# A change to a kernel

A Trainium2 kernel in raw Bass. Each change is traced through the code before it is run; then its result is given, and at the end why.

## The inputs

From the reference program:

~~~python
D_MODEL = 1024
BATCH = 1
SEQ = 2048
DEPTH = 1
DEC_BATCH = 8
DEC_SEQ = 4
PAST_LEN = 16384
PAGE_SIZE = 128
MIX_W = D_MODEL
H_GLA = 4
DV_GLA = MIX_W // 2 // H_GLA
DK_GLA = DV_GLA // 2
GLA_RANK = 16
GLA_TAU = 16.0
H_GDN = 4
DK_GDN = MIX_W // 2 // H_GDN
DV_GDN = DK_GDN
GDN_CONV_W = 4
D_FF = ((8 * D_MODEL // 3) + 127) // 128 * 128
FFN_CONV_W = 3
CHUNK = 32
EPS = 1e-6
GLA_QK = H_GLA * DK_GLA
GLA_V = H_GLA * DV_GLA
GDN_QK = H_GDN * DK_GDN
GDN_V = H_GDN * DV_GDN
GDN_CONV_C = 2 * GDN_QK + GDN_V
IN_SIZES = [GLA_QK, GLA_QK, GLA_V, GLA_V, GLA_RANK, GDN_CONV_C, GDN_V, H_GDN, H_GDN]
N_IN = sum(IN_SIZES)
IN_IDX = list(np.cumsum(IN_SIZES)[:-1].tolist())
kernel_name = "hymba_gla_gdn_convffn_step"
_drawn_inputs = setup_inputs
def setup_inputs(seed: int = 0) -> dict:
    key = jax.random.key(seed)
    ks = jax.random.split(key, 24)
    nrm = jax.random.normal
    f32 = jnp.float32
    dt_min, dt_max = 0.001, 0.1
    dt0 = jnp.exp(jax.random.uniform(ks[13], (DEPTH, H_GDN), f32) * (np.log(dt_max) - np.log(dt_min)) + np.log(dt_min))
    return {
        "x_prompt": nrm(ks[0], (BATCH, SEQ, D_MODEL), f32),
        "x_sample": nrm(ks[1], (DEC_BATCH, DEC_SEQ, D_MODEL), f32),
        "state_gla": 0.3 * nrm(ks[2], (DEPTH, DEC_BATCH, H_GLA, DK_GLA, DV_GLA), f32),
        "state_gdn": 0.1 * nrm(ks[3], (DEPTH, DEC_BATCH, H_GDN, DK_GDN, DV_GDN), f32),
        "state_gdn_conv": nrm(ks[4], (DEPTH, DEC_BATCH, GDN_CONV_W - 1, GDN_CONV_C), f32),
        "state_ffn_conv": nrm(ks[5], (DEPTH, DEC_BATCH, FFN_CONV_W - 1, 2 * D_FF), f32),
        "norm1_g": 1.0 + 0.02 * nrm(ks[6], (DEPTH, D_MODEL), f32),
        "w_in": nrm(ks[7], (DEPTH, D_MODEL, N_IN), f32) * D_MODEL ** -0.5,
        "gla_w_a2": nrm(ks[8], (DEPTH, GLA_RANK, GLA_QK), f32) * GLA_RANK ** -0.5,
        "gla_b_a": 0.1 * nrm(ks[9], (DEPTH, GLA_QK), f32),
        "gla_norm_g": 1.0 + 0.02 * nrm(ks[10], (DEPTH, DV_GLA), f32),
        "gdn_conv_w": nrm(ks[11], (DEPTH, GDN_CONV_W, GDN_CONV_C), f32) * GDN_CONV_W ** -0.5,
        "gdn_a_log": jnp.log(jax.random.uniform(ks[12], (DEPTH, H_GDN), f32, 1.0, 16.0)),
        "gdn_dt_bias": dt0 + jnp.log(-jnp.expm1(-dt0)),
        "gdn_norm_g": 1.0 + 0.02 * nrm(ks[14], (DEPTH, DV_GDN), f32),
        "w_out": nrm(ks[15], (DEPTH, MIX_W, D_MODEL), f32) * MIX_W ** -0.5,
        "norm2_g": 1.0 + 0.02 * nrm(ks[16], (DEPTH, D_MODEL), f32),
        "w_up": nrm(ks[17], (DEPTH, D_MODEL, 2 * D_FF), f32) * D_MODEL ** -0.5,
        "ffn_conv_w": nrm(ks[18], (DEPTH, FFN_CONV_W, 2 * D_FF), f32) * FFN_CONV_W ** -0.5,
        "w_down": nrm(ks[19], (DEPTH, D_FF, D_MODEL), f32) * D_FF ** -0.5,
        "norm_f_g": 1.0 + 0.02 * nrm(ks[20], (D_MODEL,), f32),
    }
def setup_inputs(seed=0):
    import zlib
    import numpy as np
    out = dict(_drawn_inputs(seed))
    spreads = {}
    factors = {'gla_norm_g': 6.229, 'gdn_norm_g': 7.196, 'norm2_g': 2.864, 'norm_f_g': 2.95}
    for name, (base, spread) in spreads.items():
        noise = np.random.default_rng([zlib.crc32(name.encode()), seed]).standard_normal(out[name].shape)
        drawn = base * np.exp(spread * noise) if base else spread * noise
        out[name] = __import__('jax').numpy.asarray(drawn.astype(out[name].dtype))
    for name, factor in factors.items():
        out[name] = (out[name] * factor).astype(out[name].dtype)
    return out
~~~

## The kernel

This version passes the check below. Parts that the changes do not touch are left out, as marked.

~~~python
# ... lines 1 to 6 stand in the diff
I32 = mybir.dt.int32
ALU = mybir.AluOpType
ACT = mybir.ActivationFunctionType
AX_X = mybir.AxisListType.X
D = 1024
T = 2048
NB, TS = 8, 4
S = NB * TS
# ... lines 15 to 17 left out
H = 4
# ... lines 19 to 25 left out
GW = NIN // GROUPS
O_QA, O_VA, O_GA, O_LOW, O_QKV, O_Z, O_BETA, O_DEC = 0, 512, 1024, 1536, 1552, 3088, 3600, 3604
EPS = 1e-6
ABS_BITS = 0x7FFFFFFF
SPANS = [64, 32, 16, 8, 4, 2, 1]
NL = len(SPANS)
SAMPLE_LEVELS = [NL - 2, NL - 1]
# ... lines 33 to 39 stand in the diff
UB = 5
UW = ALL // UB
YT = TILES + 1
A_MQ_GLA, A_MK_GDN, A_TAPS, A_WU, A_X = 9216, 10240, 10752, 11588, 14080
# ... lines 44 to 51 left out
def mixers(nc, arena, s_states_out, x_prompt, x_sample, x_t, state_gla, state_gdn, state_conv, norm1_g, w_in, w_a2, b_a,
           gla_g, conv_w, a_log, dt_bias, gdn_g, w_out, norm2_g, resid, hn_t,
           gla_p, gdn_p, conv_p, gla_s, gdn_s, conv_s, w_up, ffn_taps):
    with ExitStack() as ctx:
        def sb(name, shape, dt=F32):
            return ctx.enter_context(nc.sbuf_tensor(name, shape, dt))
        bank = [ctx.enter_context(nc.psum_tensor(f"mixer_bank{i}", [C, 512], F32)) for i in range(8)]
        w = arena[:, :].rearrange("p (k n) -> p k n", k=KT)
        ident = sb("ident", [C, C])
        ones = sb("ones", [C, C])
        level = sb("level", [C, NL, C])
# ... lines 63 to 93 left out
        qka = sb("qka", [C, 4, C])
# ... lines 95 to 98 left out
        ke = ex
        qe = sb("qe", [C, NL, 2, C])
# ... lines 101 to 104 left out
        at = sb("at", [C, 2, 2, C])
# ... lines 106 to 125 left out
        xi, xit = (shared(qe_, i) for i in range(2))
        pp = (shared(qe_, 2), shared(ex_, 2))
# ... lines 128 to 153 left out
        def sem(name):
            taken.append(ctx.enter_context(nc.semaphore(name)))
            return taken[-1]
# ... lines 157 to 199 left out
        s_qe_made = sem("qe_made")
        s_at_done = sem("at_done")
        s_at_level = sem("at_level")
# ... lines 203 to 229 left out
        s_qk_done = sem("qk_done")
        s_ab_made = sem("ab_made")
        s_ltm_made = sem("ltm_made")
        s_pp_cleared = sem("pp_cleared")
# ... lines 234 to 239 stand in the diff
        s_og_done = sem("og_done")
        s_sg_done = sem("sg_done")
        s_sg_new = sem("sg_new")
        s_wt_done = sem("wt_done")
# ... lines 244 to 283 left out
        s_held = sem("held")
        block = ctx.enter_context(nc.Block())
        def heads(b):
            return bank[b][:, :].rearrange("p (h i) -> p h i", h=H)
        def ring(g):
            return 1 if g == 0 else g % 2
        def blocks(v, l, r):
            span = SPANS[l]
            if len(v.shape) == 2:
                return v.rearrange("p (b r i) -> p b r i", r=2, i=span)[:, :, r, :]
            return v.rearrange("p g (b r i) -> p g b r i", r=2, i=span)[:, :, :, r, :]
# ... lines 295 to 300 stand in the diff
        def _(sp):
            x_columns = x_t.rearrange("(k p) n -> p k n", p=C)
            sp.dma_start(xc[:, :, :], x_columns[:, :, 0:C]).then_inc(s_xc_loaded, 16)
            sp.dma_start(xt[:, :], x_prompt[0:C, :]).then_inc(s_x_loaded, 16)
            def w_group(g):
                cols = slice(g * GW, (g + 1) * GW)
                sp.dma_start(w[:, :, cols], w_in.rearrange("(k p) n -> p k n", p=C)[:, :, cols])\
# ... lines 308 to 319 left out
            for p in range(3):
                cols = slice(p * 512, p * 512 + 512)
                sp.dma_start(taps[p][0:4, :], conv_w[:, cols]).then_inc(s_taps_loaded, 16)
                sp.dma_start(taps[p][4:28, :], state_conv[:, cols]).then_inc(s_taps_loaded, 16)
# ... lines 324 to 329 left out
            def wo_chunks(j, last):
                for i in range(4, last):
                    sp.wait_ge(s_wo_used, 16 * j + i - 3)
                    wo_chunk(j, i)
            def out_stores(t, rows, columns, n, reload):
# ... lines 335 to 339 left out
                sp.sem_inc(s_held, 1)
# ... lines 341 to 353 left out
            with sp.Fori(1, TILES - 2) as t:
                before = sp.snap(t - 1)
# ... lines 356 to 359 left out
                sp.sem_inc(s_held, 1)
# ... lines 361 to 401 left out
            for g in range(2):
                for half, part, slot in X_PARTS:
                    c0 = 2 * N0 * g + N0 * part
# ... lines 405 to 429 left out
        def _(gp):
            gp.memset(ident[:, :], 0.0).then_inc(s_ident_made, 1)
# ... lines 432 to 444 left out
            for l, span in enumerate(SPANS):
                v = level[:, l, :].rearrange("p (b r i) -> p b r i", r=2, i=span)[:, :, 1, :]
# ... lines 447 to 449 left out
            def within(v, pattern, row, length, low):
                steps = pattern if low else [[-p, n] for p, n in pattern]
                return gp.affine_select(out=v, in_=v, compare_op=ALU.is_ge, fill=0.0,
                                        base=0 if low else length - 1, pattern=steps,
                                        channel_multiplier=row if low else -row)
            for low in (True, False):
# ... lines 456 to 458 left out
                for l, span in enumerate(SPANS):
                    v = level[:, l, :].rearrange("p (b r i) -> p b r i", r=2, i=span)[:, :, 1, :]
                    x = within(v, [[-2 * span, C // (2 * span)], [0, span]], 1, span, low)
# ... lines 462 to 464 left out
            gp.tensor_tensor(incl_s[:, :], ident[0:S, 0:S], level[0:S, la_, 0:S], ALU.add)\
# ... lines 466 to 471 left out
            def mixer(t, n, sample, out):
                N = S if sample else C
                levels = SAMPLE_LEVELS if sample else range(NL)
# ... lines 475 to 477 left out
                gp.sem_inc(s_held, 1)
# ... lines 479 to 484 left out
                gp.tensor_tensor(ug[0:N, :, 0:N], m[0:N, 0:N].unsqueeze(1).to_broadcast([N, H, N]),
                                 gg[0:N, :].unsqueeze(2).to_broadcast([N, H, N]), ALU.mult)\
                    .then_inc(s_ug_made, 1)
                inv = list(reversed(levels))
                base = NL * t
                for a, l in enumerate(inv):
                    gp.wait_ge(s_lt_made, n)
                    gp.wait_ge(s_p_done, base + a)
# ... lines 493 to 502 stand in the diff
            gp.wait_ge(s_proj_done, GROUPS * (TILES + 1))
            gp.memset(hs_gla[:, :, :, :], 0.0).then_inc(s_hs_cleared, 1)
            mixer(TILES, TILES + 1, True, True)
# ... lines 506 to 516 left out
        def _(pe):
            def project(m, part, N):
# ... lines 519 to 521 left out
                if quarter == 0:
                    if g in (1, 3):
                        pe.wait_ge(s_proj_out, GROUPS * (m - 1) + g - g // 2)
                    elif g == 2 and (not isinstance(m, int) or m >= 3):
                        pe.wait_ge(s_out_out, 2 * m - 4)
                    elif g >= 4:
# ... lines 528 to 530 left out
                for k in range(quarter * KT // 4, (quarter + 1) * KT // 4):
                    x = pe.matmul(bank[ring(g)][0:N, 0:GW], hnt[:, k, 0:N], w[:, k, g * GW:(g + 1) * GW],
# ... lines 533 to 535 left out
            def project_out(t, part, N, banks_free):
# ... lines 537 to 542 left out
                for k in range(quarter * KT // 4, (quarter + 1) * KT // 4):
                    i = 8 * e + k
                    pe.wait_ge(s_wo_loaded[i % 4], 64 * (t - 1) + 16 * (i // 4 + 1))
                    pe.matmul(bank[0][0:N, :], mixt[k // H][:, k % H, 0:N], wo[i % 4][:, :],
# ... lines 547 to 553 left out
            def turn_heads(t, N):
# ... lines 555 to 557 left out
                for g in range(4):
                    x = pe.transpose(heads(2)[:, g, 0:N], proj[0:N, g * C:(g + 1) * C], ident[0:N, 0:N])
# ... lines 560 to 562 left out
                pe.transpose(bank[6][0:RANK, 0:N], proj[0:N, O_LOW:O_LOW + RANK], ident[0:N, 0:N])\
                    .then_inc(s_turned, 1)
            def mixer(t, n, sample, fill, turn_y, following):
                N = S if sample else C
                levels = list(SAMPLE_LEVELS if sample else range(NL))
# ... lines 568 to 570 left out
                for p in range(3):
                    if p == 2:
                        pe.wait_ge(s_mix_out, 2 * t)
                    for g in range(4):
                        c0 = O_QKV + (4 * p + g) * C
                        x = pe.transpose(heads(3 + p)[:, g, 0:N], proj[0:N, c0:c0 + C], ident[0:N, 0:N])
# ... lines 577 to 582 left out
                fill(0, 2)
                pe.wait_ge(s_g_made, n)
                pe.matmul(bank[6][0:N, 128:128 + H], (incl_s if sample else incl)[0:N, 0:N], gg[0:N, :],
                          start=True, stop=True)
                pe.matmul(bank[6][0:N, 132:132 + H], (seq_s if sample else ones)[0:N, 0:N], gg[0:N, :],
                          start=True, stop=True).then_inc(s_gcum_done, 1)
                fill(2, 4)
# ... lines 590 to 595 left out
                else:
                    x = pe.matmul(bank[2][:, :], ones[:, :], ug[:, :, :].rearrange("p h i -> p (h i)"),
                                  start=True, stop=True)
                x.then_inc(s_grow_done, 1)
                fill(4, 9)
                half = (len(levels) + 1) // 2
                pe.wait_ge(s_qe_made, 2 * t + 1)
# ... lines 603 to 625 stand in the diff
                        for h in range(H):
                            x = pe.matmul(heads(3 + p)[:, h, 0:N], ones[:, :], th_s[:, 4 * p + h, :],
                                          start=True, stop=True)
                    else:
                        x = pe.matmul(bank[3 + p][:, :], ones[:, :],
# ... lines 631 to 633 left out
                fill(18, 20)
                pe.wait_ge(s_gcol_out, n)
                for g in range(2):
                    x = pe.transpose(bank[6][0:N, 256 + g * C:256 + (g + 1) * C], kl[:, g, 0:N], ident[:, :])
                x.then_inc(s_kl_turned, 1)
                pe.wait_ge(s_norm_ln, n)
                for h in range(H):
                    x = pe.transpose(heads(4)[0:N, h, :], cv[:, 8 + h, 0:N], ident[:, :])
                x.then_inc(s_v_turned, 1)
                def gla_out():
                    pe.wait_ge(s_va_copied, n)
                    pe.wait_ge(s_at_level, (NL + 1) * t + len(levels) + 1)
# ... lines 646 to 651 left out
                    for h in range(H):
                        pe.matmul(heads(6)[0:N, h, :], at[0:N, h % 2, h // 2, 0:N], va[0:N, h, :],
# ... lines 654 to 664 left out
                fill(20, 21)
                pe.wait_ge(s_qk_normed, n)
                for h in range(H):
                    x = pe.transpose(heads(3)[0:N, h, :], cv[:, 4 + h, 0:N], ident[:, :])
# ... lines 669 to 677 left out
                fill(21, 22)
# ... lines 679 to 690 left out
                def turn_mixed(g):
# ... lines 692 to 694 left out
                    for h in range(H):
                        x = pe.transpose(heads(7 - 2 * g)[:, h, 0:N], osq[g][0:N, h, :], ident[0:N, 0:N])
                    x.then_inc(s_mix_turned, 1)
                for a, l in enumerate(reversed(levels)):
                    new = pp[a % 2]
                    if a == 5:
                        turn_mixed(0)
                    pe.wait_ge(s_ltm_made, NL * t + a + 1)
                    pe.wait_ge(s_xi_new, (NL - 1) * t + a)
                    for h in range(H):
                        if a:
                            x = pe.matmul(packed(heads(5)[0:N, h, 0:N // 2], l), ltm[0:N, h, 0:N],
                                          blocks(xi[0:N, h, 0:N], l, 0), start=True, stop=True)
# ... lines 708 to 726 stand in the diff
                            x = pe.transpose(heads(4)[0:N, h, 0:N], new[0:N, h, 0:N], ident[0:N, 0:N])
                    x.then_inc(s_dx_done, 1)
                    fill(22 + 2 * a if a == 1 and not sample else 23 + 2 * a, 24 + 2 * a)
                if sample:
                    turn_mixed(0)
                inv_done = NL * t + len(levels)
                pe.wait_ge(s_xit_new, inv_done)
                for h in range(H):
                    x = pe.matmul(heads(5)[:, h, 0:N], kb[0:N, h, :], xit[0:N, h, 0:N], start=True, stop=True)
                x.then_inc(s_wt_done, 1)
                fill(36, 37)
# ... lines 738 to 744 left out
                for h in range(H):
                    pe.matmul(heads(2)[0:N, h, :], xit[0:N, h, 0:N], vb[0:N, h, :], start=True, stop=False)
# ... lines 747 to 754 left out
                fill(37, 38)
                pe.wait_ge(s_xi_new, (NL - 1) * t + len(levels) - 1)
# ... lines 757 to 823 left out
            def fills(t, m, banks_free):
                def fill(i, j):
                    for part in range(i, j):
                        if part < 16 and part % 2 == 0:
                            if t is not None:
                                project_out(t, part // 2, C, banks_free)
                        elif m is not None:
                            project(m, part // 2 if part < 16 else part - 8, C)
# ... lines 832 to 857 left out
        def _(act):
# ... lines 859 to 892 left out
            def mixer(t, n, sample, out, fill, front):
                N = S if sample else C
                levels = list(SAMPLE_LEVELS if sample else range(NL))
                act.wait_ge(s_turned, 5 * t + 2)
                act.wait_ge(s_a_done, t)
                act.copy(lowt[:, 0:N], bank[6][0:RANK, 0:N]).then_inc(s_low_out, 1)
# ... lines 899 to 924 left out
                act.wait_ge(s_at_done, ROUNDS * t)
                act.wait_ge(s_qe_made, 2 * t)
                act.mul(qka[:, 0:2, 0:N], heads(2)[:, 0:2, 0:N], DKA ** -0.5)
                act.copy(qka[:, 2:4, 0:N], heads(2)[:, 2:4, 0:N]).then_inc(s_qka_out, 1)
# ... lines 929 to 984 left out
                act.copy(ked[0:N, :], bank[6][0:N, 256:512]).then_inc(s_ked_out, 1)
# ... lines 986 to 1048 left out
            def fills(n, m):
                def fill(g):
                    if g == 0:
                        act.wait_ge(s_turned, 5 * n)
                    if g == 1:
                        act.wait_ge(s_va_copied, n)
                    if g == 2:
                        act.wait_ge(s_gates_silu, 2 * n)
                    if g == 7:
                        act.wait_ge(s_d_rel, n)
                        act.wait_ge(s_gates_tanh, 3 * n)
                    evacuate(m, g, C)
# ... lines 1061 to 1077 left out
        def _(dve):
            def front_out(m, N):
                dve.wait_ge(s_xc_loaded, 16 * m)
                dve.wait_ge(s_proj_done, GROUPS * (m - 1))
                dve.tensor_tensor(hnt[:, :, 0:N], xc[:, :, 0:N], g1[:, :].unsqueeze(2).to_broadcast([C, KT, N]),
                                  ALU.mult).then_inc(s_hn_out, 1)
            def evacuate_out(t, e, N):
# ... lines 1085 to 1088 left out
                dve.sem_inc(s_held, 1)
                cols = slice(e * 512, e * 512 + 512)
                dve.tensor_tensor(yo[0:N, cols], bank[0][0:N, :], xr[0:N, cols], ALU.add).then_inc(s_out_out, 1)
            def keep_y(t, N):
                dve.wait_ge(s_y_turned, t)
                dve.wait_ge(s_resid_stored, 16 * t)
                for b in range(2):
                    x = dve.tensor_tensor(hs[:, 4 * b:4 * b + 4, 0:N], heads(b)[:, :, 0:N],
                                          g2[:, 4 * b:4 * b + 4].unsqueeze(2).to_broadcast([C, 4, N]), ALU.mult)
                x.then_inc(s_hs_made, 1)
            def mixer(t, n, sample, out, front):
                N = S if sample else C
                levels = list(SAMPLE_LEVELS if sample else range(NL))
# ... lines 1102 to 1104 left out
                dve.sem_inc(s_held, 1)
                dve.tensor_tensor(drel[0:N, :], proj[0:N, O_DEC:O_DEC + H], dtb[0:N, :], ALU.add)\
                    .then_inc(s_d_rel, 1)
                dve.wait_ge(s_d_rel, n)
                dve.tensor_scalar(dabs[0:N, :].bitcast(I32), drel[0:N, :].bitcast(I32), ABS_BITS, None,
# ... lines 1110 to 1128 stand in the diff
                        dve.wait_ge(s_tap, 4 * t + tap)
                    for c in range(CT):
                        if sample:
                            src = cx[:, c, 0:NB * 7].rearrange("p (b i) -> p b i", b=NB)[:, :, tap:tap + TS]
# ... lines 1133 to 1169 left out
                for l in levels + [E_LAST]:
                    span = SPANS[l] if l < NL else (TS if sample else C)
                    width = 2 * span if l < NL else span
                    b = bcum[:, :, 0:N].rearrange("p g (b i) -> p g b i", i=width)
                    dve.tensor_tensor(ex[:, l, :, 0:N].rearrange("p g (b i) -> p g b i", i=width), b,
                                      b[:, :, :, span - 1:span].to_broadcast([C, 2, N // width, width]),
# ... lines 1176 to 1178 left out
                if sample:
                    for l in levels + [E_LAST, E_ZERO]:
# ... lines 1181 to 1190 left out
                dve.wait_ge(s_p_out, NL * t)
# ... lines 1192 to 1196 left out
                dve.tensor_copy(gcol[0:N, :], bank[6][0:N, 128:132])
                dve.tensor_copy(gend[0:N, :], bank[6][0:N, 132:136]).then_inc(s_gcol_out, 1)
# ... lines 1199 to 1203 left out
                half = (len(levels) + 1) // 2
                for some in (levels[:half], levels[half:]):
                    for l in some:
                        dve.tensor_tensor(blocks(qe[:, l, :, 0:N], l, 1), blocks(qka[:, 0:2, 0:N], l, 1),
                                          blocks(ex[:, l, :, 0:N], l, 1), ALU.mult)
                        x = dve.tensor_tensor(blocks(ke[:, l, :, 0:N], l, 0), blocks(qka[:, 2:4, 0:N], l, 0),
                                              blocks(ex[:, l, :, 0:N], l, 0), ALU.mult)
                    if l == levels[-1]:
                        dve.tensor_tensor(q0[:, :, 0:N], qka[:, 0:2, 0:N], ex[:, E_ZERO, :, 0:N], ALU.mult)
                        x = dve.tensor_tensor(kl[:, :, 0:N], qka[:, 2:4, 0:N], ex[:, E_LAST, :, 0:N], ALU.mult)
                    x.then_inc(s_qe_made, 1)
                for g, c0 in enumerate((O_GA, O_Z)):
                    dve.wait_ge(s_gates_tanh, 3 * t + g + 1)
                    dve.scalar_tensor_tensor(out=gate[0:N, g, :, :].rearrange("p h v -> p (h v)"),
                                             in0=gate[0:N, g, :, :].rearrange("p h v -> p (h v)"), scalar=1.0,
# ... lines 1219 to 1232 stand in the diff
                dve.wait_ge(s_conv_tanh, n)
                for p in range(3):
                    x = dve.scalar_tensor_tensor(out=cv[:, 4 * p:4 * p + 4, 0:N],
                                                 in0=tq[:, 4 * p:4 * p + 4, 0:N], scalar=1.0,
# ... lines 1237 to 1253 left out
                dve.tensor_tensor(dti[0:N, :, 0:N], dtt[0:N, :, 0:N],
                                  m_.unsqueeze(1).to_broadcast([N, H, N]), ALU.mult)\
                    .then_inc(s_dti_made, 1)
                if sample:
                    dve.memset(at[0:S, :, :, 0:S], 0.0).then_inc(s_at_cleared, 1)
                    dve.wait_ge(s_at_cleared, 2)
                if sample:
                    turn_levels(0, len(levels))
                    evacuate_out(t, 1, C)
                turn_levels(len(levels) if sample else 6, NL + 1)
# ... lines 1264 to 1271 left out
                dve.tensor_tensor(kb[0:N, :, :], heads(3)[0:N, :, :],
                                  begcol[0:N, :].unsqueeze(2).to_broadcast([N, H, DV]), ALU.mult)\
# ... lines 1274 to 1276 left out
                dve.tensor_tensor(kh[0:N, :, :], heads(3)[0:N, :, :],
                                  gdec[0:N, :].unsqueeze(2).to_broadcast([N, H, DV]), ALU.mult)\
# ... lines 1279 to 1285 left out
                dve.wait_ge(s_ltm_made, NL * t)
# ... lines 1287 to 1295 left out
                if sample:
                    dve.wait_ge(s_qg_made, n)
                    for g in range(2):
                        dve.tensor_tensor(mq_gla[:, g, :, :], cols_s[:, :, :],
                                          q0[:, g, 0:S].unsqueeze(1).to_broadcast([C, NB, S]), ALU.mult)
                    for h in range(H):
                        x = dve.tensor_tensor(mq_gdn[:, h, :, :], cols_s[:, :, :],
                                              cv[:, h, 0:S].unsqueeze(1).to_broadcast([C, NB, S]), ALU.mult)
                    x.then_inc(s_masked_qk, 1)
                    keep_y(t, C)
                def keep_gla():
                    dve.wait_ge(s_sg_done, n)
                    for h in range(H):
                        r = slice(64 * (h % 2), 64 * (h % 2) + 64)
# ... lines 1310 to 1325 left out
                unit = ident[0:N, 0:N].unsqueeze(1).to_broadcast([N, H, N])
                for a, l in enumerate(reversed(levels)):
                    last = a == len(levels) - 1
                    some = [N, H, N // (2 * SPANS[l]), SPANS[l]]
                    new = pp[a % 2][0:N, :, 0:N]
                    extra = NL - len(levels) if last else 0
                    if a == 0 and sample:
                        sum_squares()
                    dve.wait_ge(s_p_done, NL * t + a + 1)
                    dve.wait_ge(s_dx_done, NL * t + a)
                    product = packed(heads(5)[0:N, :, 0:N // 2], l) if a else blocks(heads(5)[0:N, :, 0:N], l, 0)
                    dve.tensor_tensor(blocks(new, l, 0), product,
                                      nbeta[0:N, :].unsqueeze(2).unsqueeze(3).to_broadcast(some), ALU.mult)\
# ... lines 1339 to 1345 stand in the diff
                            keep_gla()
# ... lines 1347 to 1352 stand in the diff
                        dve.wait_ge(s_xit_new, NL * t + a)
                    if 0 < a and not last:
# ... lines 1355 to 1365 stand in the diff
                        gate_out(0)
                if sample:
                    dve.wait_ge(s_wt_out, n)
                    for h in range(H):
                        x = dve.tensor_tensor(mw_gdn[:, h, :, :], cols_s[:, :, :],
                                              wt[:, h, 0:S].unsqueeze(1).to_broadcast([C, NB, S]), ALU.mult)
                    x.then_inc(s_masked_w, 1)
                if sample:
# ... lines 1374 to 1376 left out
                    for h in range(H):
                        eb = ex[:, E_ZERO, h // 2, 0:S].rearrange("p (b i) -> p b i", b=NB)[:, :, TS - 1:TS]
                        x = dve.tensor_tensor(hs_gla[:, h, :, :], hs_gla[:, h, :, :],
                                              eb.to_broadcast([C, NB, DV]), ALU.mult)
                    x.then_inc(s_sg_scaled, 1)
                    dve.wait_ge(s_sg_scaled, 1)
                def add_gla(first, last):
                    for pos in range(first, last):
                        h, q = divmod(pos, 2)
                        r = slice(64 * (h % 2), 64 * (h % 2) + 64)
# ... lines 1387 to 1389 left out
                def add_gdn(first, last):
                    for pos in range(first, last):
# ... lines 1392 to 1399 left out
                if not sample:
                    dve.wait_ge(s_od_done, n)
                    dve.tensor_tensor(hgdn[:, :, :], hgdn[:, :, :],
                                      egrow[:, :, C - 1:C].to_broadcast([C, H, DV]), ALU.mult)\
# ... lines 1404 to 1412 left out
                if sample:
                    add_gla(2, 8)
                    dve.wait_ge(s_od_done, n)
                    for h in range(H):
                        eb = egrow[:, h, 0:S].rearrange("p (b i) -> p b i", b=NB)[:, :, TS - 1:TS]
                        x = dve.tensor_tensor(hs_gdn[:, h, :, :], hs_gdn[:, h, :, :],
                                              eb.to_broadcast([C, NB, DV]), ALU.mult)
# ... lines 1420 to 1426 left out
            for v, x in ((one, 1.0), (eps, EPS), (eps4, 4 * EPS), (lnq, -0.5 * math.log(DV))):
                x = dve.memset(v[:, :], x)
            x.then_inc(s_hs_stored, 16)
            dve.memset(ones[:, :], 1.0)
            dve.memset(hgla[:, :, :], 0.0)
            dve.memset(hgdn[:, :, :], 0.0)
            dve.memset(cx[:, :, 0:3], 0.0).then_inc(s_halo_kept, 1)
            dve.memset(at[:, :, :], 0.0).then_inc(s_at_cleared, 1)
            dve.wait_ge(s_g1_loaded, 16)
            for m in (1, 2):
                front_out(m, C)
            dve.wait_ge(s_masks_made, 6)
            mixer(0, 1, False, False, lambda: front_out(3, C))
# ... lines 1440 to 1451 left out
def mlp(nc, arena, s_states_out, w_up, w_down, norm_f_g, resid, hn_t, y_p, y_s, ffn_p, ffn_s):
    with ExitStack() as ctx:
        def sb(name, shape, dt=F32):
            return ctx.enter_context(nc.sbuf_tensor(name, shape, dt))
# ... lines 1456 to 1465 left out
        bank = [ctx.enter_context(nc.psum_tensor(f"mlp_bank{i}", [C, 512], F32)) for i in range(8)]
        run_bank, p_bank, q_bank = bank[0:2], bank[2], bank[3]
# ... lines 1468 to 1475 left out
        ident = sb("ident_mlp", [C, C])
# ... lines 1477 to 1493 left out
        def sem(name):
            return ctx.enter_context(nc.semaphore(name))
# ... lines 1496 to 1521 left out
        s_m1, s_m2, s_m3, s_m4, s_m5, s_m6, s_m7 = (sem(f"product{i}") for i in range(1, 8))
# ... lines 1523 to 1571 left out
        def _(sp):
            def x_blocks(ps):
# ... lines 1574 to 1576 left out
                for g in range(G):
                    for half, part, slot in X_PARTS:
                        c0 = t0 + 2 * N * g + N * part
                        sp.dma_start(xb[:, slot, :, g * N:(g + 1) * N],
                                     src[:, half * HK:(half + 1) * HK, c0:c0 + N]).then_inc(s_x_in[g], 16)
# ... lines 1582 to 1592 left out
            def start(ps):
# ... lines 1594 to 1596 left out
                for b in range(4):
                    rows = slice(ps * T // 2 + b // 2 * 512, ps * T // 2 + b // 2 * 512 + 512)
                    cols = slice(b % 2 * 512, b % 2 * 512 + 512)
# ... lines 1600 to 1655 left out
        def _(pe):
            def product(out, left, slot, ps, g, first):
# ... lines 1658 to 1663 left out
            def m1(ps, f, p, g):
# ... lines 1665 to 1669 left out
                product(run_bank[(p * ps + g) % 2], wu[p][:, 0, 0:HK, :], B11, ps, g, True).then_inc(s_m1, 1)
            def up(ps, f, p, fill):
# ... lines 1672 to 1675 left out
                for g in range(G):
# ... lines 1677 to 1682 left out
                    product(p_bank, a12, B21, ps, g, True).then_inc(s_m2, 1)
# ... lines 1684 to 1690 left out
                    product(run, ws[p][:, S2, :, :], T2, ps, g, False).then_inc(s_m6, 1)
                    if not (fixed(f, 1) and ps == 0 and g == 0):
                        pe.wait_ge(s_q2_added, J)
                    product(q_bank, ws[p][:, S1, :, :], T1, ps, g, True).then_inc(s_m5, 1)
                    pe.wait_ge(s_u2_out, J + 1)
                    product(run, ws[p][:, S3, :, :], T3, ps, g, False).then_inc(s_m7, 1)
# ... lines 1697 to 1701 left out
                    product(run, a22, T4, ps, g, False).then_inc(s_m4, 1)
                    pe.wait_ge(s_q1_added, J + 1)
                    product(q_bank, ws[p][:, S4, :, :], B22, ps, g, False).then_inc(s_m3, 1)
# ... lines 1705 to 1712 left out
            def down(ps, i, p, half, first, last):
# ... lines 1714 to 1719 left out
                for o in range(14 * half + first, 14 * half + min(last, 14)):
# ... lines 1721 to 1727 left out
                    pe.matmul(bank[4 + o % 4][:, :], left, right, start=True, stop=True).then_inc(s_down_done, 1)
# ... lines 1729 to 1785 left out
        def _(act):
            def m1_out(ps, f, p, g):
                N = PASSES[ps][2]
                c0 = 2 + 2 * N * g
# ... lines 1790 to 1794 left out
                act.copy(raw[p][0][:, c0:c0 + N], run_bank[(p * ps + g) % 2][:, 0:N]).then_inc(s_m1_out, 1)
            def first_taps(ps, f, p, g):
                _, G, N, _, _ = PASSES[ps]
                J = group(ps, f, g)
                c0 = 2 * N * g
# ... lines 1800 to 1824 left out
            def up(ps, f, p):
                _, G, N, _, _ = PASSES[ps]
                for g in range(G):
                    J = group(ps, f, g)
                    run = run_bank[(p * ps + g) % 2]
                    c0 = 2 + 2 * N * g
# ... lines 1831 to 1835 left out
                    act.copy(raw[p][0][:, c0 + N:c0 + 2 * N], run[:, 0:N]).then_inc(s_u2_out, 1)
                    act.wait_ge(s_m7, J + 1)
                    act.copy(raw[p][1][:, c0 + N:c0 + 2 * N], run[:, 0:N]).then_inc(s_u3_out, 1)
# ... lines 1839 to 1841 left out
                    act.copy(raw[p][1][:, c0:c0 + N], run[:, 0:N]).then_inc(s_c21_out, 1)
# ... lines 1843 to 1884 left out
        def _(gp):
# ... lines 1886 to 1905 left out
            def taps(ps, f, p):
# ... lines 1907 to 1910 left out
                gp.sem_inc(s_gp_held_mlp, 1)
# ... lines 1912 to 1914 left out
                gp.sem_inc(s_gp_held_mlp, 1)
# ... lines 1916 to 1920 left out
            def keep(ps, f, p):
# ... lines 1922 to 1925 left out
                gp.sem_inc(s_gp_held_mlp, 1)
# ... lines 1927 to 1936 left out
                gp.sem_inc(s_gp_held_mlp, 1)
# ... lines 1938 to 1963 left out
            gp.memset(ident[:, :], 0.0).then_inc(s_ident_made, 1)
# ... lines 1965 to 1985 left out
        def _(dve):
            def add(ps, f, p, g, between=(), behind=()):
                N = PASSES[ps][2]
                J = group(ps, f, g)
                c0 = 2 + 2 * N * g
# ... lines 1991 to 2032 left out
            def conv(ps, f, p, g, a, i):
                _, G, N, _, _ = PASSES[ps]
                J = group(ps, f, g)
                c0 = 2 * N * g
# ... lines 2037 to 2079 left out
            def down(ps, i, half):
                n = first_out(ps, i)
                for o in range(14 * half, OUTS[ps] if half else 14):
# ... lines 2083 to 2087 left out
                    dve.tensor_tensor(v, v, bank[4 + o % 4][:, :], ALU.add).then_inc(s_y_added, 1)
# ... lines 2089 to 2115 left out
            def close(ps):
                n, o = first_out(ps, PAIRS - 1), 0
                order = ORDER + (8,) * ps
                for k, t in enumerate(order):
# ... lines 2120 to 2122 left out
                    for e in range(2):
# ... lines 2124 to 2127 left out
                        if t == 8:
                            dve.tensor_copy(v, bank[4 + o % 4][0:N, :]).then_inc(s_y_added, 1)
                        else:
                            dve.tensor_tensor(v, v, bank[4 + o % 4][0:N, :], ALU.add).then_inc(s_y_added, 1)
# ... lines 2132 to 2144 left out
            def pair(ps, i, p):
                act_part, (first, second) = (partial(act_parts, ps, i - 1, 1 - p),), weight_parts(ps, i - 1)
                last = up(ps, i, p, 0, (((), act_part), (first, second)))
# ... lines 2148 to 2152 left out
                last = up(ps, i, p, 1, combine_parts(ps) if closing else ())
# ... lines 2154 to 2221 left out
~~~

## The check

Each version is built for the chip and then run in the instruction-level simulator with its race detector on. The run must end, and the outputs must be finite and agree with the reference within bounds. A version can fail by a data race, a semaphore race, a deadlock, NaN or inf, wrong values, a read of memory that it has not written, or a refusal by the build. The simulator fills memory that was never written with NaN and refuses most reads of bytes that still belong to an earlier tile. The race detector takes semaphore waits and drains, with what follows from them, as order. Queue order serves between TensorE's matmuls and transposes, except in the row-tile case below; on another engine it does not order a compute instruction's write after an earlier compute instruction's read, whatever the distance. It also counts as data races, when nothing orders them, two engines on one PSUM bank and 32-partition quadrant, reads included; two matmuls from different row tiles of one tiling mode into one bank and quadrant; and two Pool instructions in which different Q7 cores both read or both write the same 16 partitions, the cores being counted from each operand's start partition. A wait on an engine's compute instruction covers its earlier compute instructions. Most reads of SBUF or PSUM bytes last written under another tensor's name are refused, padding included.

## Change 1, to the kernel above

~~~diff
--- before.py
+++ after.py
@@ -1,6 +1,7 @@
 import math
 from contextlib import ExitStack
 from functools import partial
+from itertools import product as every
 import concourse.bass as bass
 from concourse import mybir
 F32 = mybir.dt.float32
@@ -33,7 +34,8 @@
 E_LAST, E_ZERO = NL, NL + 1
 LN_AND_EXP = "natural_log_exp_and_others"
 NE = NL + 2
-ROUNDS = (NL + 1) // 2
+ROUND = 3
+ROUNDS = (NL + ROUND) // ROUND
 DFF = 2816
 FT = DFF // C
 ALL = T + S
@@ -234,6 +236,7 @@
         s_p_done = sem("p_done")
         s_p_out = sem("p_out")
         s_dx_done = sem("dx_done")
+        s_xi_turned = sem("xi_turned")
         s_xi_new = sem("xi_new")
         s_xit_new = sem("xit_new")
         s_qg_made = sem("qg_made")
@@ -295,6 +298,19 @@
         def packed(v, l):
             names = "p (b i) -> p b i" if len(v.shape) == 2 else "p g (b i) -> p g b i"
             return v.rearrange(names, i=SPANS[l])
+        def level_out(a, l, e, N):
+            n = N // 2 if l < NL else N
+            c0 = 128 * (a % ROUND) if l < NL else 256
+            return bank[5 + 2 * e][0:N, c0:c0 + 2 * (64 if l < NL else 128)]\
+                .rearrange("p (g i) -> p g i", g=2)[:, :, 0:n]
+        def strips(l, N):
+            if l == NL:
+                return [(slice(k, k + S), slice(k, k + S), slice(k, k + S)) for k in range(0, N, S)]
+            span = SPANS[l]
+            if span < S:
+                return [(slice(k, k + S), slice(k, k + S), slice(k // 2, k // 2 + S // 2)) for k in range(0, N, S)]
+            return [(slice(k + i, k + i + S), slice(k + span, k + 2 * span), slice(k // 2, k // 2 + span))
+                    for k in range(0, N, 2 * span) for i in range(0, span, S)]
         def halves(b):
             return bank[b][:, 0:2 * C].rearrange("p (g i) -> p g i", g=2)
         @block.sync
@@ -493,10 +509,11 @@
                     gp.tensor_tensor(ltm[0:N, :, 0:N], lt[0:N, :, 0:N],
                                      level[0:N, l, 0:N].unsqueeze(1).to_broadcast([N, H, N]), ALU.mult)\
                         .then_inc(s_ltm_made, 1)
-                    if a >= 2:
-                        gp.wait_ge(s_dx_done, base + a - 1)
-                        gp.sem_inc(s_held, 1)
-                    gp.memset(blocks(pp[a % 2][0:N, :, 0:N], l, 1), 0.0).then_inc(s_pp_cleared, 1)
+                    if a in (0, len(inv) - 1):
+                        if a >= 2:
+                            gp.wait_ge(s_dx_done, base + a - 1)
+                            gp.sem_inc(s_held, 1)
+                        gp.memset(blocks(pp[a % 2][0:N, :, 0:N], l, 1), 0.0).then_inc(s_pp_cleared, 1)
             mixer(0, 1, False, False)
             with gp.Fori(1, TILES) as t:
                 mixer(t, gp.snap(t + 1), False, True)
@@ -603,23 +620,26 @@
                 pe.wait_ge(s_a_abs, n)
                 pe.wait_ge(s_a_min, n)
                 for a, l in enumerate(levels + [NL]):
-                    if a // 2 * 2 <= half < a // 2 * 2 + 2 and a % 2 == 0 or a == half == 1:
-                        pe.wait_ge(s_qe_made, 2 * n)
-                    if a >= 2 and a % 2 == 0:
-                        fill(*((9, 16) if sample else ((9, 11), (11, 13), (13, 16))[a // 2 - 1]))
-                        pe.wait_ge(s_at_level, (NL + 1) * t + a)
-                    for h in range(H):
-                        p0 = 64 * (h % 2)
-                        out = heads(5 + 2 * (h % 2))[0:N, 2 * (a % 2) + h // 2, :]
-                        if l < NL:
-                            x = pe.matmul(packed(out[:, 0:N // 2], l), ke[p0:p0 + 64, l, h // 2, 0:N],
-                                          blocks(qe[p0:p0 + 64, l, h // 2, 0:N], l, 1), start=True, stop=True)
+                    if a % ROUND == 0:
+                        if a:
+                            fill(*((9, 12), (12, 16))[a // ROUND - 1])
+                            pe.wait_ge(s_at_level, (NL + 1) * t + a)
+                        if a <= half < a + ROUND:
+                            pe.wait_ge(s_qe_made, 2 * n)
+                        pe.sem_inc(s_held, 1)
+                    for g, (keys, queries, cols), e in every(range(2), strips(l, N), range(2)):
+                        out = level_out(a, l, e, N)[keys, g, cols]
+                        r = slice(64 * e, 64 * e + 64)
+                        if l == NL:
+                            x = pe.matmul(out, qka[r, 2 + g, keys], qka[r, g, queries], start=True, stop=True)
+                        elif SPANS[l] < S:
+                            x = pe.matmul(packed(out, l), ke[r, l, g, keys], blocks(qe[r, l, g, queries], l, 1),
+                                          start=True, stop=True)
                         else:
-                            x = pe.matmul(out[:, 0:N], qka[p0:p0 + 64, 2 + h // 2, 0:N],
-                                          qka[p0:p0 + 64, h // 2, 0:N], start=True, stop=True)
-                    if a % 2 or l == NL:
+                            x = pe.matmul(out, ke[r, l, g, keys], qe[r, l, g, queries], start=True, stop=True)
+                    if a % ROUND == ROUND - 1 or l == NL:
                         x.then_inc(s_at_done, 1)
-                fill(16, 18)
+                fill(9 if sample else 16, 18)
                 pe.wait_ge(s_conv_sq, n)
                 for p in range(2):
                     if sample:
@@ -708,19 +728,24 @@
                         else:
                             x = pe.transpose(heads(5)[0:N, h, 0:N], ltm[0:N, h, 0:N], ident[0:N, 0:N])
                     x.then_inc(s_p_done, 1)
+                    if a >= 2:
+                        for h in range(H):
+                            x = pe.transpose(heads(4)[0:N, h, 0:N], xi[0:N, h, 0:N], ident[0:N, 0:N])
+                        x.then_inc(s_xi_turned, 1)
                     if a == 1 and not sample:
                         turn_y()
                     else:
                         fill(22 + 2 * a, 23 + 2 * a)
+                    last = a == len(levels) - 1
                     pe.wait_ge(s_p_out, NL * t + a + 1)
-                    pe.wait_ge(s_pp_cleared, NL * t + a + 1)
+                    if a == 0 or last:
+                        pe.wait_ge(s_pp_cleared, 2 * t + last + 1)
                     pe.wait_ge(s_xit_new, NL * t + a)
-                    if 0 < a < len(levels) - 1:
-                        for h in range(H):
-                            pe.matmul(packed(heads(3)[0:N, h, 0:N // 2], l), xit[0:N, h, 0:N],
-                                      blocks(new[0:N, h, 0:N], l, 0), start=True, stop=True)
                     for h in range(H):
-                        if a:
+                        if 0 < a and not last:
+                            x = pe.matmul(packed(heads(3)[0:N, h, 0:N // 2], l), xit[0:N, h, 0:N],
+                                          blocks(new[0:N, h, 0:N], l, 0), start=True, stop=True)
+                        elif a:
                             x = pe.matmul(packed(heads(4)[0:N, h, 0:N // 2], l), new[0:N, h, 0:N],
                                           blocks(xit[0:N, h, 0:N], l, 1), start=True, stop=True)
                         else:
@@ -1110,19 +1135,19 @@
                                   ALU.bitwise_and).then_inc(s_d_abs, 1)
                 def turn_levels(first, last):
                     for a, l in list(enumerate(levels + [NL]))[first:last]:
-                        dve.wait_ge(s_at_done, ROUNDS * t + a // 2 + 1)
+                        dve.wait_ge(s_at_done, ROUNDS * t + a // ROUND + 1)
                         dve.wait_ge(s_at_level, (NL + 1) * t + a)
                         dve.sem_inc(s_held, 1)
                         for e in range(2):
-                            out, new = at[0:N, e, :, 0:N], heads(5 + 2 * e)[0:N, 2 * (a % 2):2 * (a % 2) + 2, :]
+                            out, new = at[0:N, e, :, 0:N], level_out(a, l, e, N)
                             if l < NL:
                                 msk = blocks(level[0:N, l, 0:N].bitcast(I32), l, 1).unsqueeze(1)
                                 x = dve.copy_predicated(blocks(out, l, 1),
                                                         msk.to_broadcast([N, 2, N // (2 * SPANS[l]), SPANS[l]]),
-                                                        packed(new[:, :, 0:N // 2], l))
+                                                        packed(new, l))
                             else:
                                 msk = ident[0:N, 0:N].bitcast(I32).unsqueeze(1)
-                                x = dve.copy_predicated(out, msk.to_broadcast([N, 2, N]), new[:, :, 0:N])
+                                x = dve.copy_predicated(out, msk.to_broadcast([N, 2, N]), new)
                         x.then_inc(s_at_level, 1)
                 def conv_tap(tap):
                     if tap:
@@ -1219,14 +1244,13 @@
                                              in1=proj[0:N, c0:c0 + H * DV], op0=ALU.add, op1=ALU.mult)\
                         .then_inc(s_gates_silu, 1)
                 if not sample:
-                    turn_levels(0, 2)
+                    turn_levels(0, ROUND)
                 conv_tap(2)
                 if not sample:
-                    turn_levels(2, 4)
+                    turn_levels(ROUND, 2 * ROUND)
                 conv_tap(3)
                 if not sample:
                     dve.tensor_copy(cx[:, :, 0:3], cx[:, :, C:C + 3]).then_inc(s_halo_kept, 1)
-                    turn_levels(4, 6)
                 if out and not sample:
                     evacuate_out(t, 1, C)
                 tq = th_s if sample else th
@@ -1339,7 +1363,7 @@
                         .then_inc(s_p_out, 1 + extra)
                     if a == 0:
                         dve.wait_ge(s_p_out, NL * t + 1)
-                        dve.wait_ge(s_pp_cleared, NL * t + 1)
+                        dve.wait_ge(s_pp_cleared, 2 * t + 1)
                         dve.tensor_tensor(xi[0:N, :, 0:N], unit, new, ALU.add)\
                             .then_inc(s_xi_new, 1)
                         if not sample:
@@ -1347,6 +1371,11 @@
                             sum_squares()
                     if a == 1 and out and not sample:
                         keep_y(t, C)
+                    if a >= 2:
+                        dve.wait_ge(s_xi_turned, (NL - 2) * t + a - 1)
+                        before = levels[len(levels) - a]
+                        dve.tensor_copy(blocks(xit[0:N, :, 0:N], before, 1), blocks(heads(4)[0:N, :, 0:N], before, 1))\
+                            .then_inc(s_xit_new, 1)
                     dve.wait_ge(s_dx_done, NL * t + a + 1)
                     if a:
                         dve.wait_ge(s_xi_new, (NL - 1) * t + a)
@@ -1355,11 +1384,11 @@
                         v = blocks(xi[0:N, :, 0:N], l, 0)
                         dve.tensor_tensor(v, v, packed(heads(3)[0:N, :, 0:N // 2], l), ALU.add)\
                             .then_inc(s_xi_new, 1)
-                    if a:
+                    if a and last:
                         v = blocks(xit[0:N, :, 0:N], l, 1)
                         dve.tensor_tensor(v, v, packed(heads(4)[0:N, :, 0:N // 2], l), ALU.add)\
                             .then_inc(s_xit_new, 1)
-                    else:
+                    elif a == 0:
                         dve.tensor_tensor(xit[0:N, :, 0:N], unit, heads(4)[0:N, :, 0:N], ALU.add)\
                             .then_inc(s_xit_new, 1)
                     if a == min(3, len(levels) - 1):
~~~

### Trace

1. Hunks in order.
- Import of `itertools.product as every`. Constants `ROUND = 3`, `ROUNDS = (7+3)//3 = 3` (formerly 4).
- New semaphore `s_xi_turned`.
- New helpers `level_out` (banks 5 and 7, columns 0, 128, 256) and `strips`.
- Pool: the memset of `pp[a % 2]` now runs only for the first and last `a`.
- PE levels: rounds of three, 32-row strips, and a new `pe.sem_inc(s_held, 1)`.
- PE inversion: from `a >= 2`, transposes of `xi` into bank 4; only one product per middle level.
- DVE `turn_levels`: new counts, and sources through `level_out`.
- DVE calls: levels 0-3, 3-6, then the rest; the 4-6 call is gone.
- DVE inversion: `s_pp_cleared` counts, copies of bank 4 into `xit`, and additions only when last.

2. Round counts. A full tile has eight entries, a=0..7. `a % ROUND == ROUND - 1 or l == NL` increments at a=2, 5 and 7, so 3 per tile = `ROUNDS`. DVE waits `3t + a//3 + 1`: 1 for a=0..2, 2 for 3..5, 3 for 6 and 7. The sample tile has a=0, 1 and NL at a=2: one increment, and every wait is 3t+1. These agree.

3. Slots. a=0,1,2 take columns 0, 128, 256 with 2*64 columns each. a=3..5 reuse them after `pe.wait_ge(s_at_level, (NL + 1) * t + a)` with a=3, that is, after the DVE reads of levels 0-2. a=6 takes column 0, and NL takes 256:512, after at_level 8t+6. In the sample tile NL takes 256:512 beside slots 0 and 128. There is no overlap, and DVE reads a bank only after the round's last matmul. The fills between rounds use banks 0 and 1.

4. Are `qe` and `ke` ready? `half` is 4, and DVE increments `s_qe_made` after levels 0-3 and then 4-6. The test `a <= half < a + ROUND` is true at a=3 (3<=4<6), before a=4 needs the second part. In the sample, half=1 is met at a=0. This closes.

5. Strip geometry. Span 64: keys 0:32 and 32:64, queries 64:128, columns 0:64. Span 32: keys 0:32 and 64:96; queries 32:64 and 96:128; columns 0:32 and 32:64. Span 16: four strips, keys k:k+32, queries blocks r=1 of k:k+32, columns k/2..k/2+16. NL: diagonal 32x32 strips. Each position selected by the level mask lies in a strip: key in the first half, query in the second half of one block. Shapes match: `packed(out, l)` for span 16 is [32,1,16] against blocks [64,1,16]; for span 1 it is 16 by 1 on both sides. Output starts are 0/32/64/96 and operand rows start at 0 or 64, which the Trainium skill's tensor-engine page allows as tile positions. Row tile e=0 writes bank 5 and e=1 bank 7, so no two row tiles share a bank.

6. What do the unwritten positions hold? DVE still reads `packed(new, l)` on all N partitions. For span 64, rows 64:128 now receive no product. Bank 5 was filled by the `heads(3 + p)` transposes at p=2, four groups of N columns. Bank 7 in tile 0 has no printed full-width writer before this point; a writer may stand in left-out lines, and the waits on `s_a_abs` and `s_a_min` just before the levels fit a held product whose bank is not shown. Even if the bytes were never written, the operand goes through `copy_predicated` with a mask that is zero there, so a NaN would not be copied into `at`, which was cleared by `dve.memset(at[:, :, :], 0.0)`. Whether the simulator objects to the bare read of masked elements is not settled by a printed line. The values close; the read stays a risk. In later tiles the bank holds old finite data, since `start=True` clears bits and not data.

7. Can the moved DVE calls deadlock? PE reaches a=3 after fill(9,12) and at_level 8t+3, supplied by `turn_levels(0, ROUND)`. DVE then runs `conv_tap(2)` and waits for a=5. Part 9 was already needed before the former `turn_levels(2, 4)`, which also stood before `conv_tap(3)`. Parts 10 and 11 continue groups already begun. PE then needs at_level 8t+6 for a=6, given by `turn_levels(ROUND, 2 * ROUND)`, and fill(12,16) runs before DVE's `evacuate_out(t, 1, C)`, which needs it. In total parts 9..15 run once; the sample does fill(9,18) instead. No cycle shows in printed lines.

8. Pool clears. Two per tile: a=0 and a=6, or a=0 and a=1 in the sample, so 2t+1 and 2t+2. PE waits `2 * t + last + 1`; DVE waits 2t+1 at a=0. Are uncleared r=1 blocks read at a=1..5? PE reads only `blocks(new[0:N, h, 0:N], l, 0)` there. The whole of `new` is read only at a=0 and the last `a`, both cleared. At a=6 the memset of `pp[0]` waits dx_done base+5, the end of a=4, the last user of `pp[0]`; DVE at a=6 writes only r=0. In the sample, a=1 uses `pp[1]`, and `s_p_done` base+1 lies after the previous tile's use. This closes.

9. Semaphore `s_xit_new`. a=0 gives 1, the copies at a=2..6 give 2..6, the last addition 7. PE's waits NL*t+a are 1 at a=1, 2 at a=2, 6 at a=6; the end wants NL*t+7. The sample gives 1 and 2, and wants +2. `s_xi_turned` rises five times per tile, as `(NL - 2) * t + a - 1` says: 1 at a=2, 5 at a=6.

10. Bank 4. At a=2 the transposes overwrite the a=0 product; DVE's read of it incremented xit_new to 1, awaited by PE at a=1. At a=3 the previous copy was awaited by PE's xit_new >= NL*t+2. At a=6 the final products follow xit_new >= NL*t+6, after the copy. PE and DVE never touch bank 4 together.

11. Races on `xi` and `xit`. DVE writes `xi` at level a after `s_xi_turned` and `s_dx_done` a+1, so the transpose and product reads are past. It writes `xit` after the top wait dx_done NL*t+a, which covers PE's reads at a-1; its own previous `xit` write was awaited by `s_xit_new` in the preceding trip. PE transposes `xi` after the wait for xi_new (6t+a). PE signals `s_xi_turned` before it waits for p_out and xit_new, and DVE issues p_out before waiting for it, so no cycle forms.

12. Is the algebra kept? At a=2, `before = levels[7-2]` is the level of a=1. The level's change touches `xi` columns in r=0 and rows in r=1, so in the transpose the columns in r=1; exactly those are copied. At a=6 `xit` then carries level a=5, and the last level adds its own product. The middle product into bank 3 therefore uses the same `xit` as before.

13. Weighing. Counts, bank reuse and algebra all close. The riskiest new access is DVE's read in tile 0 of bank 7 positions outside the strips; the zero predicate in `dve.copy_predicated` keeps them out of `at`. If anything fails, a never-written read there comes first. The forecast is a pass.

Verdict before the run: it passes the check (chance of passing: 69 in 100).

### Result

The version read memory that it had not written, or went out of bounds.

~~~text
RuntimeError: Attempt to read data for psum tensor mixer_bank7 (id: 8) accessed memory that's partially uninitialized
~~~

## Trying a fix

Steps 6 and 13 found this fault. `mixer_bank7` is `bank[7]`, the e = 1 source of `turn_levels`; id 8 is only its handle. `strips` fills part of a slot, `packed(new, l)` reads all of it, and the zero mask does not excuse that read in tile 0.

~~~diff
--- before.py
+++ after.py
@@ -628,4 +628,8 @@
                             pe.wait_ge(s_qe_made, 2 * n)
                         pe.sem_inc(s_held, 1)
+                    if a == 0 and isinstance(t, int) and t == 0:
+                        for k in range(0, C, S):
+                            pe.matmul(bank[7][k:k + S, :], ones[64:C, k:k + S],
+                                      qka[64:C, :, :].rearrange("p g i -> p (g i)"), start=True, stop=True)
                     for g, (keys, queries, cols), e in every(range(2), strips(l, N), range(2)):
                         out = level_out(a, l, e, N)[keys, g, cols]
~~~

Four products write finite values to all 128 partitions and 512 columns of bank 7 once, before the first strips. They use the strips' own row tile, rows 64:128, and stand behind the same waits, so they bring no new count or engine pair. Bank 5 already gets full transposes at p = 2. The masked positions stay out of `at`. What remains is a fault in a later step that this read hid. Chance of passing: 84 in 100.

The patched version passed the check.

The run confirms that giving `bank[7]` earlier writes closes the read and that no further fault shows in this check; the patched version was not run on a chip. The patch keeps the strips and the rounds of three, and adds four TensorE products in tile 0. Their values serve no result: the strips overwrite the positions that are selected, and the zero mask keeps the rest out of `at`. The patch therefore satisfies the check's rule on unwritten memory and leaves what the kernel computes as it was. Another place is the DVE source in `turn_levels`, which could be cut to the rows and columns that `strips` fills. Leaving bank 5 as it was is borne out by the same run.

## Why change 1 failed

The rule comes from the check: a `copy_predicated` may not read data bytes never written, whether or not the value read is used. Before the change, `out = heads(5 + 2 * (h % 2))[0:N, ...]` gave every product all N rows, so each word that `packed(new[:, :, 0:N // 2], l)` read had been written in its round. By the code a chip would likely drop the stale words under the zero mask; that was not run.

The trace in hindsight. Step 6 found the place and let it go: "The values close; the read stays a risk", resting on "a mask that is zero there" and on "a writer may stand in left-out lines". The check as printed fails "a read of memory that it has not written", with no exception for masked elements. Removing the old full-row write `[0:N, ...]` was the sign. Step 6 also argued from the spread of NaN into `at`, which is a different test from the read itself. Step 13 named the correct first failure, yet forecast a pass.

Step 5 shows that the selected positions are covered; it does not cover the whole operand. The patched version passes with the semaphore counts of steps 2, 8 and 9 unchanged.

To carry over. When a change shrinks a matmul's output to the positions a predicated copy selects, check that every byte of the copy's data operand has some earlier write, the first trip included, since this check counts masked elements as read.
